# A change to a kernel

A Trainium2 kernel in raw Bass. Each change is traced through the code before it is run; then its result is given, and at the end why.

## The inputs

From the reference program:

~~~python
D_MODEL = 1024
BATCH = 1
SEQ = 256
DEPTH = 1
MLSTM_HEADS = 4
MLSTM_WIDTH = D_MODEL
MLSTM_HEAD_DIM = MLSTM_WIDTH // MLSTM_HEADS
MLSTM_CHUNK = 64
CONV_WIDTH = 4
ATTN_PATTERNS = ((128, 1), (512, 4), (2048, 16))
ATTN_GROUP_HEADS = 4
ATTN_HEAD_DIM = 128
ATTN_HEADS = ATTN_GROUP_HEADS * len(ATTN_PATTERNS)
ATTN_WIDTH = ATTN_HEADS * ATTN_HEAD_DIM
ATTN_OUT_WIDTH = ATTN_GROUP_HEADS * ATTN_HEAD_DIM
ATTN_BLOCK = 128
ALIBI_MAX_BIAS = 8.0
N_EXPERTS = 16
N_EXPERT_GROUPS = 4
EXPERTS_PER_GROUP = N_EXPERTS // N_EXPERT_GROUPS
TOP_K = 2
D_FF_EXPERT = 512
IN_SPLITS = (MLSTM_WIDTH, MLSTM_WIDTH, MLSTM_WIDTH, MLSTM_WIDTH, 2 * MLSTM_HEADS,
             ATTN_WIDTH, ATTN_WIDTH, ATTN_WIDTH, D_MODEL, D_MODEL)
IN_COLS = sum(IN_SPLITS)
EPS = 1e-6
kernel_name = "hybrid_mlstm_dilated_alibi_moe_block"
_drawn_inputs = setup_inputs
def setup_inputs(seed: int = 0) -> dict:
    key = jax.random.key(seed)
    ks = jax.random.split(key, 24)
    nrm = lambda k, shape, s: jax.random.normal(k, shape, jnp.float32) * s
    D, H = D_MODEL, MLSTM_HEADS
    i_b = nrm(ks[5], (DEPTH, H), 0.1)
    f_b = jnp.linspace(3.0, 6.0, H, dtype=jnp.float32)[None, :] + nrm(ks[6], (DEPTH, H), 0.1)
    return {
        "x": nrm(ks[0], (BATCH, SEQ, D), 1.0),
        "c": nrm(ks[1], (BATCH, D), 1.0),
        "ada_w": nrm(ks[2], (DEPTH, D, 6 * D), 0.5 * D ** -0.5),
        "ada_b": nrm(ks[3], (DEPTH, 6 * D), 0.02),
        "w_in": nrm(ks[4], (DEPTH, D, IN_COLS), D ** -0.5),
        "mlstm_conv": nrm(ks[7], (DEPTH, CONV_WIDTH, 2 * MLSTM_WIDTH), CONV_WIDTH ** -0.5),
        "mlstm_gate_b": jnp.concatenate([i_b, f_b], axis=-1),
        "mlstm_norm_g": 1.0 + nrm(ks[8], (DEPTH, MLSTM_WIDTH), 0.02),
        "w_branch_m": nrm(ks[9], (DEPTH, MLSTM_WIDTH, D), MLSTM_WIDTH ** -0.5),
        "w_branch_a": nrm(ks[10], (DEPTH, ATTN_OUT_WIDTH, D), ATTN_OUT_WIDTH ** -0.5),
        "w_out": nrm(ks[11], (DEPTH, D, D), D ** -0.5),
        "router_w": nrm(ks[12], (D, N_EXPERTS), D ** -0.5),
        "router_b": nrm(ks[13], (N_EXPERTS,), 0.01),
        "w_gate_e": nrm(ks[14], (DEPTH, N_EXPERTS, D, D_FF_EXPERT), D ** -0.5),
        "w_up_e": nrm(ks[15], (DEPTH, N_EXPERTS, D, D_FF_EXPERT), D ** -0.5),
        "w_down_e": nrm(ks[16], (DEPTH, N_EXPERTS, D_FF_EXPERT, D), D_FF_EXPERT ** -0.5),
        "norm_mix_g": 1.0 + nrm(ks[17], (DEPTH, D), 0.02),
        "norm_ffn_g": 1.0 + nrm(ks[18], (DEPTH, D), 0.02),
        "final_norm_g": 1.0 + nrm(ks[19], (D,), 0.02),
    }
def setup_inputs(seed=0):
    import zlib
    import numpy as np
    out = dict(_drawn_inputs(seed))
    spreads = {}
    factors = {'mlstm_norm_g': 8.0, 'norm_mix_g': 5.663, 'norm_ffn_g': 2.811, 'final_norm_g': 2.838}
    for name, (base, spread) in spreads.items():
        noise = np.random.default_rng([zlib.crc32(name.encode()), seed]).standard_normal(out[name].shape)
        drawn = base * np.exp(spread * noise) if base else spread * noise
        out[name] = __import__('jax').numpy.asarray(drawn.astype(out[name].dtype))
    for name, factor in factors.items():
        out[name] = (out[name] * factor).astype(out[name].dtype)
    return out
~~~

## The kernel

This version passes the check below. Parts that the changes do not touch are left out, as marked.

~~~python
import math
from contextlib import ExitStack
import concourse.bass as bass
from concourse import mybir
ALU = mybir.AluOpType
ACT = mybir.ActivationFunctionType
F32 = mybir.dt.float32
F32R = mybir.dt.float32r
I32 = mybir.dt.int32
AX_X = mybir.AxisListType.X
P = 128
D = 1024
KT = D // P
T = 256
TT = T // P
NB = 512
KB = 4
EPS = 1e-6
NEG = -1e30
MH, MD = 4, 256
AH, AD, AG = 12, 128, 3
AM = AH // AG
PATTERNS = ((128, 1), (512, 4), (2048, 16))
NE, FF = 16, 512
GROUPS, PER = 4, 4
SLOTS = 64
VISITS = T // SLOTS
RAW, RING = 4, 3
IF_AT = 4 * D
IF_N = 2 * MH
IN_GROUPS = (
# ... lines 32 to 40 left out
GROUP_LIST = IN_GROUPS + [("bm", 0, True), ("bm", NB, True), ("ba", 0, True), ("ba", NB, True),
                          ("wo", 0, False), ("wo", NB, False)]
EARLY = 3
BLOCKS = [(_g, _h * KB, _h == 0, _h == 1) for _h in range(2) for _g in range(EARLY)]
# ... lines 45 to 48 left out
LAST_BLOCK = {g: b for b, (g, _, _, end) in enumerate(BLOCKS) if end}
NBLK = len(BLOCKS)
BLK_IN = 2 * len(IN_GROUPS)
AHEAD = RING - 1
CONV_AT = {3: (0, 0), 4: (0, 1), 5: (1, 0), 6: (1, 1), 7: (2, 0), 8: (3, 0), 9: (3, 1), 10: (2, 1)}
# ... lines 54 to 80 left out
RSLOTS = 19
CHUNKS = 2 * PAIRS * 6
def near(start, kk, k):
    return slice(start + kk // k * k * P + kk % k, start + (kk // k + 1) * k * P, k)
def nearby(row):
    return row.rearrange("q (h p k) -> q h k p", p=P, k=KB)
def dealt(row):
    return row.rearrange("q (h k p) -> q h k p", p=P, k=KB)
PARTS = [(matrix, half) for matrix in ("gate", "up", "down") for half in range(2)]
NPART = len(PARTS)
def build(nc, A, out):
    with ExitStack() as ctx:
        base = (nc.sbuf_base + 63) // 64 * 64
        ctx.enter_context(nc.sbuf_tensor("arena", [P, (nc.sbuf_usable_end - base) // 4 - 32], F32))
        K = 1024
# ... lines 96 to 106 left out
        def sem(name):
            return ctx.enter_context(nc.semaphore(name))
        raw = [at(f"raw{i}", 8 * i, [P, KB, NB]) for i in range(RAW)]
        hi = [at(f"hi{i}", 32 + 8 * i, [P, KB, NB], F32R) for i in range(RING)]
        lo = [at(f"lo{i}", 56 + 8 * i, [P, KB, NB], F32R) for i in range(RING)]
# ... lines 112 to 135 left out
        x_res = at("x_res", 164, [P, TT, D])
        mod = at("mod", 172, [P, 4, D])
# ... lines 138 to 143 left out
        scratch = at("scratch", 136, [P, TT, NB])
        x_res_t = [at("x_res_t0", 188, [P, KB, T]), at("x_res_t1", 156, [P, KB, T])]
        rt = at("rt", 160, [P, 16, TT, NE])
        squares = at("squares", 162, [P, NB])
        xg_hi = at("xg_hi", 120, [P, TT, D], F32R)
        xg_lo = at("xg_lo", 128, [P, TT, D], F32R)
        xe_t = at("xe_t", 156, [P, KT, 4 * SLOTS])
        onehot = at("onehot", 136, [P, TT, 4 * SLOTS], F32R)
# ... lines 152 to 165 left out
        ident = small("ident", [P, P])
        ones = small("ones", [P, P])
# ... lines 168 to 175 left out
        slot_tab = at("slot_tab", tables_at, [P, TT, VISITS * NE + 2])
        comb_tab = at("comb_tab", tables_at + 544 / K, [P, TT, VISITS * NE + 2])
        slot_off = at("slot_off", tables_at + 1088 / K, [P, VISITS, NE])
        rw_scaled = at("rw_scaled", tables_at + 1344 / K, [P, KT, NE])
        shift_part = at("shift_part", tables_at + 1344 / K + 512 / K, [P, KT, NE])
        slot_id = bias_a[:, 0:SLOTS]
        tri_lt = bias_a[:, 128:256]
# ... lines 183 to 190 left out
        st = small("st", [P, 40])
# ... lines 192 to 202 left out
        logit_shift = small("logit_shift", [P, NE])
# ... lines 204 to 206 left out
        many = small("many", [P, 2])
        many_i = small("many_i", [P, 2], I32)
        ps = [ctx.enter_context(nc.psum_tensor(f"ps{i}", [P, 512], F32)) for i in range(8)]
# ... lines 210 to 215 left out
        hi_ready, lo_ready, block_done = sem("hi_ready"), sem("lo_ready"), sem("block_done")
        evac_act, evac_dve = sem("evac_act"), sem("evac_dve")
        consts_ready, acc_zero, ones_column = sem("consts_ready"), sem("acc_zero"), sem("ones_column")
        pick_zero, pick_ready = sem("pick_zero"), sem("pick_ready")
        pool_step, act_step, dve_step = sem("pool_step"), sem("act_step"), sem("dve_step")
        pe_side, act_side, dve_side = sem("pe_side"), sem("act_side"), sem("dve_side")
        qk_ready = sem("qk_ready")
        x_again, fin_loaded = sem("x_again"), sem("fin_loaded")
        ring_loaded = [sem(f"ring_loaded{i}") for i in range(RSLOTS)]
# ... lines 225 to 230 stand in the diff
            "sg_ready", "he_ready", "he_turned", "he_t_ready", "y_out", "y_hi_ready", "y_split"))
        moe_done, squared, last_var, last_sqrt, last_rms, out_early, out_act, out_dve, stored = (sem(n) for n in (
            "moe_done", "squared", "last_var", "last_sqrt", "last_rms", "out_early", "out_act", "out_dve", "stored"))
        order = {"pe": [], "act": [], "dve": []}
        def plan():
# ... lines 236 to 242 left out
            for s in range(NBLK):
# ... lines 244 to 300 left out
                if s == LAST_BLOCK[25]:
# ... lines 302 to 310 stand in the diff
        made = {"pe": 0, "act": 0, "dve": 0}
        def after(eng, *events):
            for e in events:
                engine, count = where[e]
                eng.wait_ge(side_sem[engine], count)
        def event(ins, name):
            engine, count = where[name]
            made[engine] += 1
            assert made[engine] == count, (name, made[engine], count)
            ins.then_inc(side_sem[engine], 1)
        def stepper(eng, s):
            count = [0]
            def step(ins):
                count[0] += 1
                ins.then_inc(s, 1)
                eng.wait_ge(s, count[0])
# ... lines 327 to 333 left out
        def evacuated(eng, g):
            e = evac_engine(g)
            groups = [x for x in range(len(GROUP_LIST)) if evac_engine(x) == e]
            if e == "dve":
                groups = conv_order + groups[len(conv_order):]
            eng.wait_ge(evac_dve if e == "dve" else evac_act, groups.index(g) + 1)
# ... lines 340 to 354 left out
        def block_source(item):
# ... lines 356 to 359 left out
            g, k0, _, _ = BLOCKS[n]
            name, c, _ = GROUP_LIST[g]
            w = {"bm": "w_branch_m", "ba": "w_branch_a", "wo": "w_out"}.get(name, "w_in")
# ... lines 363 to 368 stand in the diff
        def _(sp):
            sp.dma_start(cs[:], A["c"].rearrange("b (p k) -> (b p) k", k=KT)).then_inc(c_loaded, 16)
            sp.dma_start(x_in[:], A["x"][0].rearrange("(t p) n -> p t n", p=P)).then_inc(x_loaded, 16)
            matrices = {"gate": A["w_gate_e"][0], "up": A["w_up_e"][0], "down": A["w_down_e"][0]}
            def load(slot, p, part, e):
                matrix, half = PARTS[part]
# ... lines 375 to 413 left out
            for n in range(4, RSLOTS):
# ... lines 415 to 424 left out
                if n in (11, 12):
                    used_up(sp, ("w", NBLK - 13 + n))
# ... lines 427 to 433 stand in the diff
                load_chunk(n)
# ... lines 435 to 462 left out
        def _(pool):
# ... lines 464 to 486 left out
            pool.dma_start(gate_b[:], A["mlstm_gate_b"][0:1, :].broadcast_to([P, IF_N])).then_inc(small_loaded, 16)
# ... lines 488 to 494 stand in the diff
        @block.scalar
        def _(act):
            A_ = nc.scalar.activation
            step = stepper(act, act_step)
            def split_hi(b):
                src = raw_here(act, ("w", b))
                if b >= RING:
                    act.wait_ge(block_done, b - RING + 1)
                nc.scalar.copy(hi[b % RING][:], src[:]).then_inc(hi_ready, 1)
# ... lines 504 to 549 left out
# ... lines 550 to 557 stand in the diff
                    act.wait_ge(small_loaded, 64)
                    event(nc.scalar.copy(wif[:, :, 0:IF_N], w_if[:]), "wif_hi")
                if s in CONV_AT:
                    gq, half = CONV_AT[s]
                    act.wait_ge(block_done, LAST_BLOCK[gq] + 1)
# ... lines 563 to 663 left out
                if s in (LAST_BLOCK[23], LAST_BLOCK[24]):
                    j = s - LAST_BLOCK[23]
                    half = slice(KB * j, KB * (j + 1))
                    after(act, f"y_f32_{j}", "ffn_col")
# ... lines 668 to 675 stand in the diff
                    for t in range(TT):
# ... lines 677 to 703 stand in the diff
            def turn_out(n):
                act.wait_ge(he_turned, n + 1)
                nc.scalar.copy(he_t[:], ps[6][:].rearrange("p (k s) -> p k s", k=FF // P)).then_inc(he_t_ready, 1)
# ... lines 707 to 723 left out
            def last_norm():
# ... lines 725 to 734 left out
# ... lines 735 to 743 stand in the diff
                gate_silu(p)
                turn_out(p)
                if p % 2 and p < PAIRS - 1:
                    for kb in (0, 2):
                        act.wait_ge(gathered, 4 * (p // 2 + 1) + kb + 1)
# ... lines 749 to 770 left out
# ... lines 771 to 784 stand in the diff
# ... lines 785 to 804 left out
                V.scalar_tensor_tensor(out=dst, in0=src[:].rearrange("p k n -> p (k n)"), scalar=cs[:, k:k + 1], in1=dst,
                                       op0=ALU.mult, op1=ALU.add).then_inc(ada_done, 1)
            def inv_rms(ss, var, name):
                event(V.tensor_scalar(var, ss, 1.0 / D, EPS, ALU.mult, ALU.add), name)
            after(dve, "x_ss")
            inv_rms(st[:, 0:2], st[:, 2:4], "x_var")
# ... lines 811 to 816 stand in the diff
                    cols = slice(n * T, (n + 1) * T)
# ... lines 818 to 848 left out
# ... lines 849 to 855 stand in the diff
# ... lines 856 to 886 left out
                if end and kind == "ba":
                    j = col // NB
                    for n, bank in enumerate(banks):
                        view = sig_ga[:, 4 * j + 2 * n:4 * j + 2 * n + 2, :]
                        ins = V.tensor_tensor(view, ps[bank][:].rearrange("p (c t) -> p c t", c=2), view, ALU.mult)
                    ins.then_inc(evac_dve, 1)
# ... lines 893 to 901 stand in the diff
# ... lines 902 to 906 left out
                        for t in range(TT):
                            view = x_res[:, t, col:col + NB]
                            ins = V.tensor_tensor(view, view, scratch[:, t, :], ALU.add)
# ... lines 910 to 933 stand in the diff
                    dve.wait_ge(consts_ready, 4)
# ... lines 935 to 1039 left out
                if s == FFN_COL_AT[1]:
# ... lines 1041 to 1048 left out
                    event(V.tensor_reduce(logit_shift[:], shift_part[:].rearrange("p k n -> p n k"), AX_X, ALU.add), "shift_sum")
# ... lines 1050 to 1100 stand in the diff
            for t in range(TT):
# ... lines 1102 to 1116 stand in the diff
                        onehot[:, t, :].rearrange("p (e s) -> p e s", e=4),
# ... lines 1118 to 1128 stand in the diff
                    ins.then_inc(y_out, 1)
            def split_y(h):
                cols = slice(h * NB, (h + 1) * NB)
                V.tensor_tensor(y_lo_e[:, cols], y_e[:, cols], y_hi_e[:, cols].bitcast(F32), ALU.subtract).then_inc(y_split, 1)
# ... lines 1133 to 1141 left out
            def split_weights(parts, src, count):
# ... lines 1143 to 1162 stand in the diff
                    gate_y()
# ... lines 1164 to 1223 left out
        def _(pe):
# ... lines 1225 to 1260 left out
            def logits(t, h):
                for k in range(KB):
                    ins = mm(ps[4][:, t * NE:(t + 1) * NE], x_res_t[h][:, k, t * P:(t + 1) * P], rw_scaled[:, KB * h + k, :],
                             start=(t == 0 and h == 0 and k == 0), stop=(h == 1 and k == KB - 1), skip_group_check=True)
                return ins
            for s, (g, k0, first, end) in enumerate(BLOCKS):
# ... lines 1267 to 1289 left out
                elif channel_major:
                    for c in range(4):
# ... lines 1292 to 1301 left out
                        for k in range(KB):
                            if s == EARLY - 1 and c == 3 and k == 2:
                                mod_columns(1, 7)
                            for n, (w, x) in enumerate(((w_hi, x_hi), (w_hi, x_lo), (w_lo, x_hi))):
                                ins = mm(dst, w[:, k, cols], x[:, k0 + k, :],
                                         start=(first and c % 2 == 0 and k == 0 and n == 0),
                                         stop=(end and k == KB - 1 and n == 2), skip_group_check=True)
# ... lines 1309 to 1323 stand in the diff
                            logits(0, 0)
# ... lines 1325 to 1445 left out
                if s == LAST_BLOCK[25] + 1:
                    after(pe, "x1_0", "mod0")
                    for t in range(TT):
                        for k in range(KB):
# ... lines 1450 to 1484 stand in the diff
                    for part in parts:
                        x = (xg_hi, xg_lo)[part]
                        for t in range(TT):
                            ins = mm(dst, x[:, t, kk * P:(kk + 1) * P], onehot[:, t, 0:cols],
                                     start=(part == 0 and kk % 2 == 0 and t == 0), stop=(part == 1 and t == TT - 1),
# ... lines 1490 to 1497 stand in the diff
                        ins = mm(ps[bank][64 * s:64 * s + 64, :], xe_t[:, kk, col + s * SLOTS:col + (s + 1) * SLOTS], w[:, k, :],
                                 start=(kk == 0), stop=(kk == KT - 1))
                        if k == KB - 1:
                            ins.then_inc(chunk_used, 1)
# ... lines 1502 to 1536 left out
            def group_slots(g):
                slots = [(2 * g + e) % RSLOTS for e in range(2)]
# ... lines 1539 to 1560 stand in the diff
                pe.wait_ge(y_out, 2 * p)
# ... lines 1562 to 1568 left out
                if p:
# ... lines 1570 to 1579 stand in the diff
# ... lines 1580 to 1582 left out
                    pe.wait_ge(xe_act, 2 * q + 1)
# ... lines 1584 to 1657 left out
~~~

## The check

Each version is built for the chip and then run in the instruction-level simulator with its race detector on. The run must end, and the outputs must be finite and agree with the reference within bounds. A version can fail by a data race, a semaphore race, a deadlock, NaN or inf, wrong values, a read of memory that it has not written, or a refusal by the build. The simulator fills memory that was never written with NaN and refuses most reads of bytes that still belong to an earlier tile.

## Change 1, to the kernel above

~~~diff
--- before.py
+++ after.py
@@ -225,6 +225,7 @@
         last_loaded = [sem(f"last_loaded{e}") for e in range(2)]
         chunk_used = sem("chunk_used")
         xg_split, weights_high, weights_split = sem("xg_split"), sem("weights_high"), sem("weights_split")
+        xe_early = sem("xe_early")
         onehot_ready, slots_turned, gathered, xe_act, xe_dve, scat_ready, scattered = (sem(n) for n in (
             "onehot_ready", "slots_turned", "gathered", "xe_act", "xe_dve", "scat_ready", "scattered"))
         sg_ready, he_ready, he_turned, he_t_ready, y_out, y_hi_ready, y_split = (sem(n) for n in (
@@ -302,9 +303,11 @@
                     dve += ["x1_0"]; act.append("x1_ss0")
                 if s == LAST_BLOCK[25] + 1:
                     pe.append("x1_turn0"); act.append("x1_turned0")
-            pe += ["wo_t0", "x1_turn1_t0", "x1_turn1_t1", "logits", "bcast3", "rank_sums"]
-            act += ["x1_ss1_t0", "x1_turned1_t0", "x1_ss1_t1", "x1_turned1_t1", "x1_sqrt", "scores", "xg_hi0", "xg_hi1", "mod3"]
-            dve += ["x1_1_t0", "x1_1_t1", "x1_var", "x1_rms", "logits_all", "picked", "ranks", "many"]
+            pe += ["wo_t0", "wo_t1_0", "x1_turn1_t0", "logits0", "x1_turn1_t1", "logits1", "bcast3", "rank_sums"]
+            act += ["x1_ss1_t0", "x1_turned1_t0", "x1_sqrt0", "x1_ss1_t1_0", "x1_ss1_t1_1", "x1_turned1_t1", "x1_sqrt1", "scores",
+                    "xg_hi0_0", "xg_hi1_0", "mod3", "xg_hi0_1", "xg_hi1_1"]
+            dve += ["x1_1_t0", "x1_var0", "x1_rms0", "x1_1_t1_0", "x1_1_t1_1", "logits_all0", "x1_copied1_t1", "x1_var1", "x1_rms1",
+                    "logits_all1", "picked", "rank0", "ranks", "comb", "many"]
         plan()
         side_sem = {"pe": pe_side, "act": act_side, "dve": dve_side}
         where = {n: (e, i + 1) for e, names in order.items() for i, n in enumerate(names)}
@@ -363,6 +366,8 @@
             return A[w][0].rearrange("(k p) n -> p k n", p=P)[:, k0:k0 + KB, c:c + NB]
         def hm_bank(h, k):
             return ps[(0, 1, 4, 5)[2 * h + k // 2]][:, (k % 2) * T:(k % 2 + 1) * T]
+        def last_bank(h):
+            return (ps[3], ps[6])[h][:, 0:T]
         m_i, m_f, m_abs, m_lf, m_cum, m_ng, m_g, m_floor, m_den, m_ss, m_rec, m_tmp = range(12)
         block = ctx.enter_context(nc.Block())
         @block.sync
@@ -427,7 +432,7 @@
                 if n in (13, 15, 17):
                     sp.wait_ge(block_done, NBLK - 2 + (n - 13) // 2)
                 load_chunk(n)
-            after(sp, "logits")
+            after(sp, "logits1")
             sp.dma_start(fin_g[:], A["final_norm_g"].rearrange("(a n) -> a n", a=1).broadcast_to([P, D])).then_inc(fin_loaded, 16)
             for n in range(RSLOTS, CHUNKS - 4):
                 sp.wait_ge(chunk_used, n - RSLOTS + 1)
@@ -488,7 +493,7 @@
             pool.dma_start(rw[:].rearrange("p (h k) n -> p h (k n)", h=2), A["router_w"].rearrange("(h p k) n -> p h (k n)", h=2, p=P)).then_inc(small_loaded, 16)
             pool.dma_start(rb[:], A["router_b"].rearrange("(a n) -> a n", a=1).broadcast_to([P, NE])).then_inc(small_loaded, 16)
             after(pool, "a_prob3")
-            nc.gpsimd.iota(slot_id, pattern=[[1, SLOTS]], base=0, channel_multiplier=0,
+            nc.gpsimd.iota(slot_id, pattern=[[1, SLOTS]], base=1, channel_multiplier=0,
                            allow_small_or_imprecise_dtypes=True).then_inc(consts_ready, 1)
             nc.gpsimd.affine_select(out=tri_lt, in_=ones[:], compare_op=ALU.is_ge, fill=0.0, base=-1,
                                     pattern=[[1, P]], channel_multiplier=-1).then_inc(consts_ready, 1)
@@ -550,8 +555,10 @@
             split_first(0)
             split_hi(1)
             for s in range(NBLK):
-                if s + AHEAD < NBLK and s + AHEAD != EARLY:
+                if s + AHEAD < NBLK and s + AHEAD != EARLY and s != LAST_BLOCK[24]:
                     split_hi(s + AHEAD)
+                if s == LAST_BLOCK[23]:
+                    split_hi(LAST_BLOCK[24] + AHEAD)
                 if s == 1:
                     split_first(1)
                 if s == WIF_AT:
@@ -668,8 +675,8 @@
                     event(nc.scalar.copy(y_hi[:, half, :], sig_gm[:, half, :]), f"y_hi{j}")
                 if s == LAST_BLOCK[25]:
                     after(act, "x1_0")
-                    step(A_(squares[:], x_res[:, 0, 0:NB], ACT.Square, accum_out=st[:, 8:9]))
-                    event(A_(squares[:], x_res[:, 1, 0:NB], ACT.Square, accum_out=st[:, 9:10]), "x1_ss0")
+                    step(A_(squares[:], x_res[:, 0, 0:NB], ACT.Square, scale=1.0 / 32.0, accum_out=st[:, 8:9]))
+                    event(A_(squares[:], x_res[:, 1, 0:NB], ACT.Square, scale=1.0 / 32.0, accum_out=st[:, 9:10]), "x1_ss0")
                     A_(st[:, 30:31], st[:, 2:3], ACT.Sqrt)
                 if s == LAST_BLOCK[25] + 1:
                     after(act, "x1_turn0")
@@ -677,27 +684,40 @@
                         ins = nc.scalar.copy(x_res_t[0][:, :, t * P:(t + 1) * P],
                                              ps[4 + t][:].rearrange("p (c t) -> p c t", c=KB))
                     event(ins, "x1_turned0")
-            for t in range(TT):
-                after(act, f"x1_1_t{t}", *(("x1_ss0",) if t == 0 else ("x1_ss1_t0",)))
-                event(A_(squares[:], x_res[:, t, NB:D], ACT.Square, accum_out=st[:, 10 + t:11 + t]), f"x1_ss1_t{t}")
-                after(act, f"x1_turn1_t{t}")
-                event(nc.scalar.copy(x_res_t[1][:, :, t * P:(t + 1) * P], ps[6 + t][:].rearrange("p (c t) -> p c t", c=KB)),
-                      f"x1_turned1_t{t}")
-            after(act, "x1_var")
-            event(A_(st[:, 24:26], st[:, 24:26], ACT.Sqrt), "x1_sqrt")
-            after(act, "logits_all")
+            def x1_square(t, cols, at_st, name, *befores):
+                after(act, *befores)
+                event(A_(squares[:, 0:cols.stop - cols.start], x_res[:, t, cols], ACT.Square, scale=1.0 / 32.0,
+                         accum_out=st[:, at_st:at_st + 1]), name)
+            def x1_root(t):
+                after(act, f"x1_var{t}")
+                event(A_(st[:, 24 + t:25 + t], st[:, 24 + t:25 + t], ACT.Sqrt), f"x1_sqrt{t}")
+            x1_square(0, slice(NB, D), 10, "x1_ss1_t0", "x1_1_t0", "x1_ss0")
+            after(act, "x1_turn1_t0")
+            event(nc.scalar.copy(x_res_t[1][:, :, 0:P], ps[1][:].rearrange("p (c t) -> p c t", c=KB)), "x1_turned1_t0")
+            x1_root(0)
+            x1_square(1, slice(NB, NB + T), 11, "x1_ss1_t1_0", "x1_1_t1_0", "x1_ss1_t0")
+            x1_square(1, slice(NB + T, D), 13, "x1_ss1_t1_1", "x1_1_t1_1", "x1_ss1_t1_0")
+            after(act, "x1_turn1_t1")
+            event(nc.scalar.copy(x_res_t[1][:, 2:4, P:T], ps[7][:, T:2 * T].rearrange("p (c t) -> p c t", c=2)), "x1_turned1_t1")
+            x1_root(1)
+            after(act, "logits_all0", "logits_all1")
             event(A_(rt[:, 0], rt[:, 1], ACT.Sigmoid), "scores")
-            for t in range(TT):
-                event(A_(dealt(xg_hi[:, t, :]), nearby(x_res[:, t, :]), ACT.Copy, scale=st[:, 14 + t:15 + t]), f"xg_hi{t}")
+            def gather_rows(t, h):
+                cols = slice(h * NB, (h + 1) * NB)
+                event(A_(dealt(xg_hi[:, t, cols]), nearby(x_res[:, t, cols]), ACT.Copy, scale=st[:, 14 + t:15 + t]), f"xg_hi{t}_{h}")
+            gather_rows(0, 0)
+            gather_rows(1, 0)
             after(act, "bcast3")
             for n in range(2):
                 ins = nc.scalar.copy(mod[:, 3, n * NB:(n + 1) * NB], ps[6 + n][:])
             event(ins, "mod3")
-            def fill_xe(kb, cols, bank):
+            gather_rows(0, 1)
+            gather_rows(1, 1)
+            def fill_xe(kb, cols, bank, done=xe_act):
                 for kk in (2 * kb, 2 * kb + 1):
                     ins = A_(xe_t[:, kk, 0:cols], ps[bank][:, (kk % 2) * T:(kk % 2) * T + cols], ACT.Identity,
                              scale=ffn_col[:, 1, kk:kk + 1], bias=ffn_col[:, 0, kk:kk + 1])
-                ins.then_inc(xe_act, 1)
+                ins.then_inc(done, 1)
             def gate_silu(n):
                 act.wait_ge(chunk_used, 2 * (n * NPART + 2))
                 A_(sg[:], ps[4][:], ACT.Silu).then_inc(sg_ready, 1)
@@ -735,9 +755,11 @@
                 last_store(0)
                 last_scale(1)
                 last_store(1)
-            for kb in (0, 2):
+            for kb in range(3):
                 act.wait_ge(gathered, kb + 1)
-                fill_xe(kb, 4 * SLOTS, 4 + kb)
+                if kb == 2:
+                    after(act, "comb")
+                fill_xe(kb, 4 * SLOTS, 4 + kb, xe_early if kb == 1 else xe_act)
             for p in range(PAIRS):
                 if p:
                     round_y(p - 1)
@@ -771,14 +793,14 @@
         def _(dve):
             V = nc.vector
             step = stepper(dve, dve_step)
-            ramp = rt[:, 15, 0, :]
-            def split_lo(b):
+            def split_lo(b, tiles=slice(0, KB)):
                 dve.wait_ge(hi_ready, whole(b) + 1)
                 if b == 2:
                     dve.wait_ge(acc_done, 1)
                 src = raw[POS[("w", b)] % RAW]
-                V.tensor_tensor(lo[b % RING][:], src[:], hi[b % RING][:].bitcast(F32), ALU.subtract
-                                ).then_inc(lo_ready, 1)
+                ins = V.tensor_tensor(lo[b % RING][:, tiles, :], src[:, tiles, :], hi[b % RING][:, tiles, :].bitcast(F32), ALU.subtract)
+                if tiles.stop == KB:
+                    ins.then_inc(lo_ready, 1)
             def ada(a):
                 if a < ADA_FIRST:
                     dve.wait_ge(ada_landed[a], 32)
@@ -811,6 +833,9 @@
             after(dve, "x_sqrt")
             event(V.reciprocal(st[:, 6:8], st[:, 4:6]), "x_rms")
             after(dve, "c_silu")
+            def mean_square(t, first, last):
+                event(V.scalar_tensor_tensor(out=st[:, 24 + t:25 + t], in0=first, scalar=EPS, in1=last, op0=ALU.add, op1=ALU.add),
+                      f"x1_var{t}")
             def rows_out(j, bank):
                 dve.wait_ge(rows_summed, (4, 6)[j])
                 for n in range(2):
@@ -849,7 +874,7 @@
             split_lo(1)
             ada(4)
             for s in range(NBLK):
-                if s + AHEAD < NBLK and s != 1:
+                if s + AHEAD < NBLK and s not in (1, LAST_BLOCK[24]):
                     split_lo(s + AHEAD)
                 if s == 0:
                     ada(5)
@@ -893,9 +918,13 @@
                     evacuated(dve, g)
                     half = slice(KB * j, KB * (j + 1))
                     event(V.tensor_tensor(sig_gm[:, half, :], sig_gm[:, half, :], sig_ga[:, half, :], ALU.add), f"y_f32_{j}")
+                    if j == 0:
+                        split_lo(LAST_BLOCK[24] + AHEAD, slice(0, 2))
                     after(dve, f"y_hi{j}")
                     event(V.tensor_tensor(y_lo[:, half, :], sig_gm[:, half, :], y_hi[:, half, :].bitcast(F32), ALU.subtract),
                           f"y_lo{j}")
+                    if j == 0:
+                        split_lo(LAST_BLOCK[24] + AHEAD, slice(2, 4))
                 if end and kind == "wo":
                     j = col // NB
                     if j == 0:
@@ -910,24 +939,34 @@
                         event(ins, "x1_0")
                         V.memset(slot_tab[:, :, VISITS * NE:VISITS * NE + 2], -1.0)
                         V.memset(comb_tab[:, :, VISITS * NE:VISITS * NE + 2], 0.0)
-                        for j in range(NE):
-                            V.memset(ramp[:, j:j + 1], float(NE - j))
+                        V.memset(rt[:, 2], 0.0)
+                        V.memset(rt[:, 11:15], 0.0)
+                        V.memset(st[:, 12:13], 0.0)
                         for v in range(VISITS):
-                            V.memset(slot_off[:, v, :], -1.0 - v * SLOTS)
+                            V.memset(slot_off[:, v, :], -1.0 * v * SLOTS)
                     else:
-                        for t in range(TT):
-                            if t == 0:
-                                after(dve, "wo_t0")
+                        after(dve, "wo_t0")
+                        step(V.tensor_tensor(scratch[:, 0, :], ps[banks[0]][:], mod[:, 0, col:col + NB], ALU.mult))
+                        event(V.tensor_tensor(x_res[:, 0, col:col + NB], x_res[:, 0, col:col + NB], scratch[:, 0, :], ALU.add), "x1_1_t0")
+                        after(dve, "x1_ss0", "x1_ss1_t0")
+                        mean_square(0, st[:, 8:9], st[:, 10:11])
+                        after(dve, "x1_sqrt0")
+                        event(V.reciprocal(st[:, 14:15], st[:, 24:25]), "x1_rms0")
+                        for n in range(2):
+                            if n == 0:
+                                after(dve, "wo_t1_0")
                             else:
                                 dve.wait_ge(block_done, s + 1)
-                            ins = V.tensor_tensor(scratch[:, t, :], ps[banks[t]][:], mod[:, 0, col:col + NB], ALU.mult)
-                            if t == 0:
+                            cols = slice(n * T, (n + 1) * T)
+                            ins = V.tensor_tensor(scratch[:, 1, cols], last_bank(n), mod[:, 0, col + n * T:col + (n + 1) * T],
+                                                  ALU.mult)
+                            if n == 0:
                                 step(ins)
                             else:
                                 ins.then_inc(evac_dve, 1)
                                 evacuated(dve, g)
-                            view = x_res[:, t, col:col + NB]
-                            event(V.tensor_tensor(view, view, scratch[:, t, :], ALU.add), f"x1_1_t{t}")
+                            view = x_res[:, 1, col + n * T:col + (n + 1) * T]
+                            event(V.tensor_tensor(view, view, scratch[:, 1, cols], ALU.add), f"x1_1_t1_{n}")
                 if s in ADA_AT:
                     ada(ADA_AT[s])
                 if s == MASKS_AT:
@@ -1050,51 +1089,70 @@
                 if s == SHIFT_LOGIT_AT:
                     after(dve, "shift_logit")
                     event(V.tensor_copy(logit_shift[:], ps[7][:, 0:NE]), "logit_shift")
-            after(dve, "x1_ss0", "x1_ss1_t0", "x1_ss1_t1")
-            step(V.tensor_tensor(st[:, 24:26], st[:, 8:10], st[:, 10:12], ALU.add))
-            inv_rms(st[:, 24:26], st[:, 24:26], "x1_var")
-            after(dve, "x1_sqrt")
-            event(V.reciprocal(st[:, 14:16], st[:, 24:26]), "x1_rms")
-            SC, SEL, IN, T1, T2, OH1, OH2, KEY, W, PICK, R = range(11)
-            after(dve, "logits", "x1_rms", "logit_shift")
-            for t in range(TT):
-                ins = V.scalar_tensor_tensor(out=rt[:, SEL, t, :], in0=ps[4][:, t * NE:(t + 1) * NE], scalar=st[:, 14 + t:15 + t],
-                                             in1=logit_shift[:], op0=ALU.mult, op1=ALU.add)
-            event(ins, "logits_all")
+            SC, SEL, GR, T1, TOP, WINS, W, R, PICK = 0, 1, 2, 3, 4, 5, 8, 10, 9
+            def scale_logits(t):
+                after(dve, f"logits{t}", f"x1_rms{t}", "logit_shift")
+                event(V.scalar_tensor_tensor(out=rt[:, SEL, t, :], in0=ps[4][:, t * NE:(t + 1) * NE], scalar=st[:, 14 + t:15 + t],
+                                             in1=logit_shift[:], op0=ALU.mult, op1=ALU.add), f"logits_all{t}")
+            scale_logits(0)
+            step(V.tensor_tensor(st[:, 11:12], st[:, 9:10], st[:, 11:12], ALU.add))
+            after(dve, "x1_turn1_t1")
+            event(V.tensor_copy(x_res_t[1][:, 0:2, P:T], ps[7][:, 0:T].rearrange("p (c t) -> p c t", c=2)), "x1_copied1_t1")
+            after(dve, "x1_ss1_t1_1")
+            mean_square(1, st[:, 11:12], st[:, 13:14])
+            after(dve, "x1_sqrt1")
+            event(V.reciprocal(st[:, 15:16], st[:, 25:26]), "x1_rms1")
+            scale_logits(1)
             after(dve, "scores")
             step(V.tensor_tensor(rt[:, SEL], rt[:, SC], rb[:].unsqueeze(1).broadcast_to([P, TT, NE]), ALU.add))
-            sel4 = rt[:, SEL].rearrange("p t (g j) -> p (t g) j", j=PER)
-            pairs = rt[:, 12:15].rearrange("p a t e -> p (a t e)")[:, 0:TT * GROUPS * 6].rearrange("p (g j) -> p g j", j=6)
-            n = 0
-            for apart in range(1, PER):
-                width = PER - apart
-                ins = V.tensor_tensor(pairs[:, :, n:n + width], sel4[:, :, 0:width], sel4[:, :, apart:PER], ALU.add)
-                n += width
-            step(ins)
-            gscore = rt[:, T1].rearrange("p t e -> p (t e)")[:, 0:TT * GROUPS]
-            step(V.tensor_reduce(gscore, pairs, AX_X, ALU.max))
-            def one_hot_first(src3, best, key, dst3, width, pick=ALU.is_equal):
-                step(V.tensor_reduce(best, src3, AX_X, ALU.max))
-                for t in range(TT):
-                    ins = V.scalar_tensor_tensor(out=key[:, t, :], in0=src3[:, t, :], scalar=best[:, t:t + 1],
-                                                 in1=ramp[:, 0:width], op0=ALU.is_equal, op1=ALU.mult)
+            def beats(table, values):
+                for apart in range(1, PER):
+                    n = PER - apart
+                    V.tensor_tensor(table[:, :, apart:apart + 5 * (n - 1) + 1:5], values[:, :, 0:n], values[:, :, apart:PER], ALU.is_ge)
+                    low = PER * apart
+                    ins = V.tensor_tensor(table[:, :, low:low + 5 * (n - 1) + 1:5], values[:, :, apart:PER], values[:, :, 0:n], ALU.is_gt)
                 step(ins)
-                step(V.tensor_reduce(best, key, AX_X, ALU.max))
-                step(V.tensor_tensor(dst3, key, best.unsqueeze(2).broadcast_to([P, TT, width]), pick))
-            best = st[:, 24:26]
-            gs3 = gscore.rearrange("p (t g) -> p t g", t=TT)
-            key4 = rt[:, KEY, :, 0:GROUPS]
-            out_of = rt[:, T2].rearrange("p t e -> p (t e)")[:, 0:TT * GROUPS]
-            one_hot_first(gs3, best, key4, out_of.rearrange("p (t g) -> p t g", t=TT), GROUPS, ALU.not_equal)
-            step(V.scalar_tensor_tensor(out=rt[:, IN].rearrange("p t (g j) -> p (t g) j", j=PER),
-                                        in0=out_of.unsqueeze(2).broadcast_to([P, TT * GROUPS, PER]), scalar=NEG,
-                                        in1=sel4, op0=ALU.mult, op1=ALU.add))
-            one_hot_first(rt[:, IN], best, rt[:, KEY], rt[:, OH1], NE)
-            step(V.scalar_tensor_tensor(out=rt[:, IN], in0=rt[:, OH1], scalar=2 * NEG, in1=rt[:, IN],
-                                        op0=ALU.mult, op1=ALU.add))
-            one_hot_first(rt[:, IN], best, rt[:, KEY], rt[:, OH2], NE)
-            event(V.tensor_tensor(rt[:, PICK], rt[:, OH1], rt[:, OH2], ALU.add), "picked")
-            after(dve, "picked")
+            def flat(row):
+                return rt[:, row].rearrange("p t e -> p (t e)")
+            sel4 = flat(SEL).rearrange("p (g j) -> p g j", j=PER)
+            within = rt[:, 11:15].rearrange("p a t e -> p (a t e)")
+            beats(within.rearrange("p (g m) -> p g m", m=PER * PER), sel4)
+            step(V.tensor_reduce(flat(WINS), within.rearrange("p (s i) -> p s i", i=PER), AX_X, ALU.add))
+            V.tensor_scalar(flat(TOP), flat(WINS), PER - 2.5, None, ALU.is_ge)
+            step(V.scalar_tensor_tensor(out=flat(T1), in0=flat(WINS), scalar=PER - 2.5, in1=flat(SEL), op0=ALU.is_ge, op1=ALU.mult))
+            gscore = flat(W)[:, 0:TT * GROUPS]
+            step(V.tensor_reduce(gscore, flat(T1).rearrange("p (g j) -> p g j", j=PER), AX_X, ALU.add))
+            between = flat(GR)
+            beats(between.rearrange("p (t m) -> p t m", m=GROUPS * GROUPS), gscore.rearrange("p (t g) -> p t g", g=GROUPS))
+            gwins = flat(R)[:, 0:TT * GROUPS]
+            step(V.tensor_reduce(gwins, between.rearrange("p (s i) -> p s i", i=GROUPS), AX_X, ALU.add))
+            event(V.scalar_tensor_tensor(out=flat(PICK).rearrange("p (g j) -> p g j", j=PER),
+                                         in0=gwins.unsqueeze(2).broadcast_to([P, TT * GROUPS, PER]), scalar=GROUPS - 1.5,
+                                         in1=flat(TOP).rearrange("p (g j) -> p g j", j=PER), op0=ALU.is_ge, op1=ALU.mult), "picked")
+            def low_rows(t, h):
+                view = (slice(None), t, slice(h * NB, (h + 1) * NB))
+                after(dve, f"xg_hi{t}_{h}")
+                return V.scalar_tensor_tensor(out=dealt(xg_lo[view]), in0=nearby(x_res[view]), scalar=st[:, 14 + t:15 + t],
+                                              in1=dealt(xg_hi[view].bitcast(F32)), op0=ALU.mult, op1=ALU.subtract)
+            low_rows(0, 0).then_inc(xg_split, 1)
+            after(dve, "rank_sums", "picked")
+            event(V.scalar_tensor_tensor(out=rt[:, R], in0=ps[5][:, 0:TT * NE].rearrange("p (t e) -> p t e", t=TT), scalar=1.0,
+                                         in1=rt[:, PICK], op0=ALU.add, op1=ALU.mult), "rank0")
+            after(dve, "rank0")
+            dve.wait_ge(consts_ready, 6)
+            for t in range(TT):
+                ins = V.tensor_tensor(onehot[:, t, :].rearrange("p (e s) -> p e s", e=4),
+                                      slot_id.unsqueeze(1).broadcast_to([P, 4, SLOTS]),
+                                      rt[:, R, t, 0:4].unsqueeze(2).broadcast_to([P, 4, SLOTS]), ALU.is_equal)
+            ins.then_inc(onehot_ready, 1)
+            V.tensor_reduce(many[:, 0:1], ps[5][:, TT * NE:(TT + 1) * NE], AX_X, ALU.max)
+            for t in range(TT):
+                ins = V.tensor_tensor(slot_tab[:, t, 0:VISITS * NE].rearrange("p (v e) -> p v e", e=NE),
+                                      rt[:, R, t, :].unsqueeze(1).broadcast_to([P, VISITS, NE]), slot_off[:], ALU.add)
+            event(ins, "ranks")
+            low_rows(1, 0).then_inc(xg_split, 1)
+            for t in range(TT):
+                low_rows(t, 1).then_inc(xg_split, 1)
             step(V.tensor_tensor(rt[:, W], rt[:, PICK], rt[:, SC], ALU.mult))
             step(V.tensor_reduce(st[:, 26:28], rt[:, W], AX_X, ALU.add))
             step(V.reciprocal(st[:, 28:30], st[:, 26:28]))
@@ -1102,15 +1160,8 @@
                 ins = V.tensor_scalar(comb_tab[:, t, 0:VISITS * NE].rearrange("p (v e) -> p v e", e=NE),
                                       rt[:, W, t, :].unsqueeze(1).broadcast_to([P, VISITS, NE]),
                                       st[:, 28 + t:29 + t], None, ALU.mult)
-            after(dve, "rank_sums")
-            step(V.scalar_tensor_tensor(out=rt[:, R], in0=ps[4][:, 0:TT * NE].rearrange("p (t e) -> p t e", t=TT), scalar=1.0,
-                                        in1=rt[:, PICK], op0=ALU.add, op1=ALU.mult))
-            V.tensor_reduce(many[:, 0:1], ps[4][:, TT * NE:(TT + 1) * NE], AX_X, ALU.max)
-            for t in range(TT):
-                ins = V.tensor_tensor(slot_tab[:, t, 0:VISITS * NE].rearrange("p (v e) -> p v e", e=NE),
-                                      rt[:, R, t, :].unsqueeze(1).broadcast_to([P, VISITS, NE]), slot_off[:], ALU.add)
-            event(ins, "ranks")
-            after(dve, "ranks")
+            event(ins, "comb")
+            after(dve, "ranks", "comb")
             def build_onehot(q):
                 for t in range(TT):
                     ins = V.tensor_tensor(
@@ -1118,11 +1169,11 @@
                         slot_id.unsqueeze(1).broadcast_to([P, 4, SLOTS]),
                         slot_tab[:, t, 4 * q:4 * q + 4].unsqueeze(2).broadcast_to([P, 4, SLOTS]), ALU.is_equal)
                 ins.then_inc(onehot_ready, 1)
-            def fill_xe(kb, cols, bank):
+            def fill_xe(kb, cols, bank, count=1):
                 for kk in (2 * kb, 2 * kb + 1):
                     ins = V.tensor_scalar(xe_t[:, kk, 0:cols], ps[bank][:, (kk % 2) * T:(kk % 2) * T + cols],
                                           ffn_col[:, 1, kk:kk + 1], ffn_col[:, 0, kk:kk + 1], ALU.mult, ALU.add)
-                ins.then_inc(xe_dve, 1)
+                ins.then_inc(xe_dve, count)
             def gate_y(halves=(0, 1)):
                 for h in halves:
                     ins = V.tensor_tensor(y_e[:, h * NB:(h + 1) * NB], ps[6 + h][:], mod[:, 3, h * NB:(h + 1) * NB], ALU.mult)
@@ -1143,20 +1194,10 @@
                 V.tensor_copy(parts[:, :, :, 0], src).then_inc(weights_high, 1)
                 dve.wait_ge(weights_high, count)
                 return V.tensor_tensor(parts[:, :, :, 1], src, parts[:, :, :, 0].bitcast(F32), ALU.subtract)
-            dve.wait_ge(consts_ready, 6)
-            build_onehot(0)
-            for t in range(TT):
-                after(dve, f"xg_hi{t}")
-                for h in range(2):
-                    view = (slice(None), t, slice(h * NB, (h + 1) * NB))
-                    ins = V.scalar_tensor_tensor(out=dealt(xg_lo[view]), in0=nearby(x_res[view]), scalar=st[:, 14 + t:15 + t],
-                                                 in1=dealt(xg_hi[view].bitcast(F32)), op0=ALU.mult, op1=ALU.subtract)
-                ins.then_inc(xg_split, 1)
             split_weights(weights, comb_tab[:, :, 0:NE], 1).then_inc(weights_split, 1)
             event(V.tensor_scalar(many_i[:, 0:1], many[:, 0:1], float(SLOTS), None, ALU.is_gt), "many")
-            for kb in (1, 3):
-                dve.wait_ge(gathered, kb + 1)
-                fill_xe(kb, 4 * SLOTS, 4 + kb)
+            dve.wait_ge(gathered, 4)
+            fill_xe(3, 4 * SLOTS, 7, 2)
             for p in range(PAIRS):
                 if p:
                     dve.wait_ge(chunk_used, 2 * p * NPART)
@@ -1309,15 +1350,23 @@
                 else:
                     for t in range(TT):
                         rows_t = slice(t * P, (t + 1) * P)
+                        if g == len(GROUP_LIST) - 1 and t == 1:
+                            for h in range(2):
+                                for k in range(KB):
+                                    for n, (w, x) in enumerate(((w_hi, x_hi), (w_hi, x_lo), (w_lo, x_hi))):
+                                        ins = mm(last_bank(h), x[:, k0 + k, rows_t], w[:, k, h * T:(h + 1) * T],
+                                                 start=(first and k == 0 and n == 0), stop=(end and k == KB - 1 and n == 2))
+                                if end and h == 0:
+                                    event(ins, "wo_t1_0")
+                                    after(pe, "x1_1_t0")
+                                    for c in range(KB):
+                                        tr_ins = tr(ps[1][:, c * P:(c + 1) * P], x_res[:, 0, near(NB, c, KB)], ident[:])
+                                    event(tr_ins, "x1_turn1_t0")
+                            continue
                         for k in range(KB):
                             for n, (w, x) in enumerate(((w_hi, x_hi), (w_hi, x_lo), (w_lo, x_hi))):
                                 ins = mm(ps[banks[t]][:], x[:, k0 + k, rows_t], w[:, k, :],
                                          start=(first and k == 0 and n == 0), stop=(end and k == KB - 1 and n == 2))
-                            if s == NBLK - 1 and t == 1 and k == 1:
-                                after(pe, "x1_1_t0")
-                                for c in range(KB):
-                                    tr_ins = tr(ps[6][:, c * P:(c + 1) * P], x_res[:, 0, near(NB, c, KB)], ident[:])
-                                event(tr_ins, "x1_turn1_t0")
                         if s == NBLK - 1 and t == 0:
                             event(ins, "wo_t0")
                             after(pe, "x1_turned0", "logit_shift")
@@ -1450,35 +1499,29 @@
                             ins = tr(ps[4 + t][:, k * P:(k + 1) * P], x_res[:, t, near(0, k, KB)], ident[:])
                     event(ins, "x1_turn0")
             after(pe, "x1_turned1_t0")
-            logits(0, 1)
-            after(pe, "x1_1_t1")
+            event(logits(0, 1), "logits0")
+            after(pe, "x1_1_t1_0", "x1_1_t1_1")
             for k in range(KB):
                 ins = tr(ps[7][:, k * P:(k + 1) * P], x_res[:, 1, near(NB, k, KB)], ident[:])
             event(ins, "x1_turn1_t1")
-            after(pe, "x1_turned1_t1")
-            event(logits(1, 1), "logits")
+            after(pe, "x1_copied1_t1", "x1_turned1_t1")
+            event(logits(1, 1), "logits1")
             def start_sums(t, h):
                 mm(ps[2 * t + h][:], ident[:], x_res[:, t, h * NB:(h + 1) * NB], start=True, stop=False, skip_group_check=True)
-            evacuated(pe, 26)
-            for t in range(TT):
-                for h in range(2):
-                    start_sums(t, h)
             for n in range(2):
                 ins = mm(ps[6 + n][:], ones[:], mod[:, 3, n * NB:(n + 1) * NB], start=True, stop=True)
             event(ins, "bcast3")
-            def keep_busy(n):
-                for _ in range(n):
-                    mm(ps[5][:], xg_hi[:, 0, 0:P], xg_hi[:, 0, 0:NB], start=True, stop=True)
-            after(pe, "xg_hi0")
-            keep_busy(4)
-            after(pe, "logits_all", "picked")
+            evacuated(pe, 26)
+            start_sums(0, 0)
+            after(pe, "picked")
             pe.wait_ge(consts_ready, 6)
             pick = rt[:, 9]
-            mm(ps[4][:, 0:TT * NE], tri_lt, pick, start=True, stop=False, skip_group_check=True)
-            mm(ps[4][:, NE:3 * NE], ones[:], pick[:, 0, :].unsqueeze(1).broadcast_to([P, TT, NE]), start=False, stop=False,
+            mm(ps[5][:, 0:TT * NE], tri_lt, pick, start=True, stop=False, skip_group_check=True)
+            mm(ps[5][:, NE:3 * NE], ones[:], pick[:, 0, :].unsqueeze(1).broadcast_to([P, TT, NE]), start=False, stop=False,
                skip_group_check=True)
-            event(mm(ps[4][:, TT * NE:(TT + 1) * NE], ones[:], pick[:, 1, :], start=False, stop=True, skip_group_check=True),
+            event(mm(ps[5][:, TT * NE:(TT + 1) * NE], ones[:], pick[:, 1, :], start=False, stop=True, skip_group_check=True),
                   "rank_sums")
+            start_sums(0, 1)
             def gather_part(kb, cols, bank, parts=(0, 1)):
                 for kk in (2 * kb, 2 * kb + 1):
                     dst = ps[bank][:, (kk % 2) * T:(kk % 2) * T + cols]
@@ -1490,8 +1533,8 @@
                                      skip_group_check=True)
                 if parts[-1] == 1:
                     ins.then_inc(gathered, 1)
-            def gate_or_up(bank, half, slots, col):
-                for k in range(KB):
+            def gate_or_up(bank, half, slots, col, tiles=range(KB)):
+                for k in tiles:
                     kk = KB * half + k
                     for s in range(2):
                         w = ring[slots[s]][:].rearrange("p (k n) -> p k n", k=KB)
@@ -1539,22 +1582,31 @@
                 for e in range(2):
                     pe.wait_ge(ring_loaded[slots[e]], 16 * ((2 * g + e) // RSLOTS + 1))
                 return slots
-            keep_busy(3)
-            after(pe, "xg_hi1")
+            after(pe, "xg_hi0_0", "xg_hi1_0")
             pe.wait_ge(onehot_ready, 1)
-            for kb in range(4):
-                if kb == 2:
-                    after(pe, "mod3")
+            gather_part(0, 4 * SLOTS, 4, (0,))
+            after(pe, "ranks")
+            gather_part(1, 4 * SLOTS, 5, (0,))
+            pe.wait_ge(xg_split, TT)
+            for kb in range(2):
+                gather_part(kb, 4 * SLOTS, 4 + kb, (1,))
+            after(pe, "mod3", "xg_hi0_1", "xg_hi1_1")
+            for kb in (2, 3):
                 gather_part(kb, 4 * SLOTS, 4 + kb, (0,))
-            pe.wait_ge(xg_split, TT)
-            for kb in range(4):
+            slots = group_slots(0)
+            pe.wait_ge(xe_act, 1)
+            gate_or_up(4, 0, slots, 0, (0, 1))
+            pe.wait_ge(xg_split, 2 * TT)
+            for kb in (2, 3):
                 gather_part(kb, 4 * SLOTS, 4 + kb, (1,))
+            pe.wait_ge(xe_early, 1)
+            gate_or_up(4, 0, slots, 0, (2, 3))
             for p in range(PAIRS):
                 col = (p % 2) * 2 * SLOTS
-                for half in range(2):
+                for half in range(1 if p == 0 else 0, 2):
                     if p % 2 == 0:
-                        pe.wait_ge(xe_act, 2 * (p // 2) + (half + 1 if p == 0 else 2))
-                        pe.wait_ge(xe_dve, 2 * (p // 2) + (half + 1 if p == 0 else 2))
+                        pe.wait_ge(xe_act, 2 * (p // 2) + 2)
+                        pe.wait_ge(xe_dve, 2 * (p // 2) + 2)
                     else:
                         pe.wait_ge(sg_ready, p)
                     gate_or_up(4, half, group_slots(p * NPART + half), col)
@@ -1570,10 +1622,14 @@
                     pe.wait_ge(y_split, 2 * p)
                     pe.wait_ge(scat_ready, p)
                     scatter((p - 1) % 2, 0)
+                else:
+                    start_sums(1, 0)
                 pe.wait_ge(he_ready, p + 1)
                 turn_he()
                 if p:
                     scatter((p - 1) % 2, 1)
+                else:
+                    start_sums(1, 1)
                 if p % 2 and p < PAIRS - 1:
                     q = p // 2 + 1
                     pe.wait_ge(onehot_ready, q + 1)
~~~

### Trace

1. Inventory, in diff order.
   - New semaphore `xe_early`; new event names in the three `order` lists.
   - `last_bank(h)`: ps[3], ps[6], first 256 columns.
   - SP waits on `logits1`. `slot_id` base becomes 1.
   - ACT and DVE split block `LAST_BLOCK[24] + AHEAD` one block early, the lo part in two pieces.
   - Squares are scaled by 1/32. x1 statistics go per token tile: st columns 8, 9, 10, 11, 13, 24, 25, 14, 15.
   - DVE turns `slot_off` into -64v and zeroes `rt` rows 2 and 11 to 14.
   - The second half of w_out for t = 1 is cut into two column halves.
   - ACT and DVE each copy half of ps[7] into `x_res_t[1]`.
   - Top-k is rewritten as win counts. Rank sums move to ps[5]. `xg_hi` and `xg_lo` go by halves, `xg_split` now counting 4.
   - Gather, fill and gate for pair 0 are interleaved; `start_sums` is spread out.

2. Early splits. Could block `LAST_BLOCK[24]+AHEAD` overtake another on `hi_ready`? The code uses `j = s - LAST_BLOCK[23]` as 0 or 1, so `LAST_BLOCK[24] = LAST_BLOCK[23]+1`. With s = L, ACT splits L+2 and then L+3, which keeps the order. L+3 reuses hi slot L%3 and waits `block_done >= L+1`, so block L has been consumed. DVE has evacuated group 23, whose last block is L, before writing lo[L%3]. `lo_ready` rises only on the second piece (`tiles.stop == KB`), and the engine finishes its pieces in queue order. No cycle: `y_hi0` waits for `y_f32_0`, which DVE issues before its wait on `y_hi0`.

3. Last w_out group. `wo_t0` lets DVE read banks[0]. Half 0 ends in ps[3] with `wo_t1_0`, and half 1 is in ps[6] with `block_done`, so DVE reads one bank while PE writes another. The transpose of x_res tile 0 goes to ps[1] after `x1_1_t0`; the users of ps[1] before that sit in lines left out, so nothing is claimed about them. ACT reads ps[1] after `x1_turn1_t0`.

4. Mean square. 1/32 squared is 1/1024, so the accumulated sums are already means, and `mean_square` adds EPS. For t = 0, DVE waits on `x1_ss0` and `x1_ss1_t0` before reading st 8 and 10. Those waits cover both operands.

5. Mean square for t = 1. The writers of the second half's partial sums are
   `x1_square(1, slice(NB, NB + T), 11, "x1_ss1_t1_0", ...)` and `x1_square(1, slice(NB + T, D), 13, "x1_ss1_t1_1", ...)`.
   The DVE reader is
   `step(V.tensor_tensor(st[:, 11:12], st[:, 9:10], st[:, 11:12], ALU.add))`.
   Which wait puts it behind `x1_ss1_t1_0`? The removed code had `after(dve, "x1_ss0", "x1_ss1_t0", "x1_ss1_t1")` ahead of its add. In the new code the add follows `scale_logits(0)`, whose waits are `logits0`, `x1_rms0` and `logit_shift`. The explicit wait `after(dve, "x1_ss1_t1_1")` stands three lines later.

6. Could the order come indirectly? The ACT list runs `x1_ss1_t0`, `x1_turned1_t0`, `x1_sqrt0`, `x1_ss1_t1_0`. Call their act_side counts n, n+1, n+2, n+3. DVE's highest act_side wait before the add is `x1_sqrt0`, n+2. `logits0` comes from PE, which has waited on `x1_turned1_t0`, n+1, and on DVE's `x1_1_t0`. Nothing in that chain asks for n+3. `x1_1_t1_0` runs the other way, from DVE to ACT. The names are new, so a left-out line cannot wait on `x1_ss1_t1_0` by name, and the region between `for s` and the add is printed as far as it is new.

7. Consequence. After DVE signals `x1_1_t1_0`, ACT may do its 256-column square at any time, while DVE goes on to `x1_1_t1_1`, waits for `logits0` and adds. Both write st[:, 11:12], and DVE also reads it. If ACT is late, DVE adds stale contents and ACT then overwrites the sum. With usual timing ACT is probably finished, since PE still has half 1 and the logits to do, but nothing orders the pair. This is a read/write and write/write race.

8. ps[7] halves. After `x1_turn1_t1`, ACT copies `ps[7][:, T:2 * T]` and DVE copies `ps[7][:, 0:T]`. Does anything separate them? ACT waits on `x1_turn1_t1` only; DVE does too. They cover the same bank and all four quadrants. The Trainium skill's PSUM page says two engines touching one bank and quadrant at once raise a collision, ACT and DVE reads at disjoint columns included. This second exposure falls in the same class, and both engines are released by the same PE event.

9. ps[4]. Does DVE's `scale_logits(0)` read meet PE's `logits(1, 1)`? PE waits on `x1_copied1_t1`, which is later than `logits_all0` in DVE's queue. That closes it. Rank sums in ps[5] wait for `picked`, and `gather_part(1)` into ps[5] waits for `ranks`, which follows the reads of ps[5] for `rank0` and `many`.

10. Top-k. `beats` writes off-diagonal entries: apart = 1 gives slice 1:12:5, which is 1, 6, 11, and 4:15:5, which is 4, 9, 14; the diagonal 0, 5, 10, 15 stays at the memset zero. A score in the top two has at least 2 wins, and the threshold is 1.5. The top group has 3 wins against 2.5. The sum of the top two per group matches the old pair maximum. Rank+1 compared with `slot_id` from 1 agrees with `slot_off` = -64v. Unpicked gives 0, never a slot.

11. Overlays. `xe_t` rows are 1 KiB each from 156, so kb = 2 covers 160 to 162, which is `rt`; ACT waits on `comb` first. kb = 3 lies on `squares`, long finished. `xe_act` reaches 2 from kb 0 and 2, `xe_dve` jumps by 2 and `xe_early` takes kb 1, so the waits at p = 0, half 1 are met. `xg_split` reaches 4 = `2 * TT`. No cycle appears: gate tiles 0 and 1 need only kb 0.

12. Weighing. The arithmetic and the counts hold. The first unordered pair is ACT's accumulator write to st[:, 11:12] against DVE's add; the shared bank ps[7] follows directly. Both are unordered accesses, and the race detector should report the st pair even where timing would spare the values. The forecast is a data race.

Verdict before the run: it fails with a data race (chance of passing: 6 in 100).

### Result

The version failed with a data race.

~~~text
RaceCondition: Single-core race (core 0)
READ(st_153) without proper synchronization with prior op WRITE(st_153) which is Activation instruction #219, but this READ is only synchronized with Activation instructions through #218.
Prior Instruction I-1147 : ACT Activation wait:S[act_side]>=65 out=[dt.float32@squares_116_set:[[512, 128], [1, 256]], dt.float32@st_153_set+11:[[40, 128], [1, 1]]] in=[dt.float32@x_res_90_set+1536:[[2048, 128], [1, 256]], 0, 0.03125, 0] func=ActivationFunctionType.Square  update:S[act_side]++1
Current Instruction I-1974 : DVE TensorTensor out=[dt.float32@st_153_set+11:[[40, 128], [1, 1]]] in=[dt.float32@st_153_set+9:[[40, 128], [1, 1]], dt.float32@st_153_set+11:[[40, 128], [1, 1]]] op=AluOpType.add  update:S[dve_step]++1
~~~

## Trying a fix

Steps 5 to 7 found this: instruction #219, prior I-1147, is the `x1_ss1_t1_0` Square writing `st_153_set+11`; the current DVE I-1974 is the add, synchronized only through #218, `x1_sqrt0`. The repair must put that event before the add. The first edit orders step 8's ps[7] reads too.

~~~diff
--- before.py
+++ after.py
@@ -698,5 +698,5 @@
             x1_square(1, slice(NB, NB + T), 11, "x1_ss1_t1_0", "x1_1_t1_0", "x1_ss1_t0")
             x1_square(1, slice(NB + T, D), 13, "x1_ss1_t1_1", "x1_1_t1_1", "x1_ss1_t1_0")
-            after(act, "x1_turn1_t1")
+            after(act, "x1_turn1_t1", "x1_copied1_t1")
             event(nc.scalar.copy(x_res_t[1][:, 2:4, P:T], ps[7][:, T:2 * T].rearrange("p (c t) -> p c t", c=2)), "x1_turned1_t1")
             x1_root(1)
@@ -1096,4 +1096,5 @@
                                              in1=logit_shift[:], op0=ALU.mult, op1=ALU.add), f"logits_all{t}")
             scale_logits(0)
+            after(dve, "x1_ss1_t1_0")
             step(V.tensor_tensor(st[:, 11:12], st[:, 9:10], st[:, 11:12], ALU.add))
             after(dve, "x1_turn1_t1")
~~~

DVE now adds only after the accumulator write to column 11, and ACT reads ps[7] only after DVE's copy. No event count changes. Neither wait closes a cycle: the square needs `x1_1_t1_0`, signalled earlier by DVE, and the DVE copy needs PE's transpose and squares that ACT has already issued. The main remaining risk is a second fault, hidden by this early stop, in the rewritten gather or in left-out lines. That leaves a pass likely. Chance of passing: 79 in 100.

The patched version passed the check.

The pass confirms that the wait on `x1_ss1_t1_0` closes the reported race without a deadlock; the patched version was not run on a chip. The wait cures that fault. The first hunk keeps both copies but gives up their overlap, since ACT now reads ps[7] after DVE. No run tested it alone, so it is not proven that the check needs it. On a chip the overlap of the two reads is itself the collision that step 8 names, so that order is needed there.

## Why change 1 failed

The rule comes from the message and the code: where no drain or barrier stands between them, a reader on another engine must be ordered after a compute writer by a wait whose count includes the writer's increment or that of a later compute instruction of the same engine, or by a chain of waits that starts from one of these. Before the change, one wait on all the `x1_ss` events stood ahead of the add, and ACT alone copied ps[7] after its transpose.

A chip has the same hole. If ACT is late, the add takes stale data and the square may then overwrite the sum (not run).

The trace in hindsight. The forecast was right, by the reported pair. Steps 5 and 6 decided it, and both hold: the add precedes any wait on `x1_ss1_t1_0`, and the highest ACT wait is n+2 against n+3.

The recount also holds for the slices 1, 6, 11 and 4, 9, 14, for `xe_t` at 160 to 162, and for `xg_split` reaching 4.

Step 3 left the earlier users of ps[1] to omitted lines. Step 2 inferred adjacent blocks from `j`, since the table's lines are left out. The patched version keeps both parts and passed, so the simulator found no fault in either.

Step 8's second exposure, both engines reading ps[7], is absent from the patched version, because ACT waits for DVE's copy. The results do not show whether the checker would have reported it.

To carry over. When a joint reduction is split into per-tile pieces and its common wait is removed, find for each operand of every add the wait, direct or through a chain, that puts the add after that operand's writer. When a PSUM read is split between ACT and DVE, check that the two halves lie in different banks or in different 32-partition quadrants, or that a wait separates the reads.
